# A change to a kernel

A Trainium2 kernel in raw Bass. Each change is traced through the code before it is run; then its result is given, and at the end why.

## The inputs

From the reference program:

~~~python
D_MODEL = 2048
BATCH = 1
SEQ = 256
DEPTH = 1
CHUNK = 64
N_MIXERS = 2
EPS = 1e-6
GLA_HEADS = 4
GLA_KEY_WIDTH = D_MODEL // 2
GLA_VAL_WIDTH = D_MODEL
GLA_DK = GLA_KEY_WIDTH // GLA_HEADS
GLA_DV = GLA_VAL_WIDTH // GLA_HEADS
GLA_GATE_RANK = 16
GLA_GATE_TEMP = 16.0
GLA_IN_WIDTH = 2 * GLA_KEY_WIDTH + 2 * GLA_VAL_WIDTH + GLA_GATE_RANK
S5_WIDTH = D_MODEL // 2
S5_GROUP = 16
S5_GROUPS = S5_WIDTH // S5_GROUP
S5_STATE = 64
S5_DT_MIN = 1e-3
S5_DT_MAX = 1e-1
S5_EIG_CLIP = -1e-4
MLP_HIDDEN = 4 * D_MODEL
N_HEADS = 8
HEAD_DIM = 128
ATTN_W = N_HEADS * HEAD_DIM
MOBA_BLOCK = 256
MOBA_TOPK = 3
MOBA_QCHUNK = 64
N_BUCKETS = 32
MAX_DISTANCE = 128
LRU_W = D_MODEL // 2
LRU_BLOCKS = 8
LRU_BW = LRU_W // LRU_BLOCKS
LRU_CONV = 4
LRU_C = 8.0
SC_W = D_MODEL // 2
SC_CONV = 3
D_FF = 4 * D_MODEL
N_BRANCH = 3
IN_SPLITS = (ATTN_W, ATTN_W, ATTN_W, LRU_W, LRU_W, SC_W, SC_W, SC_W, N_BRANCH * D_MODEL)
N_IN = sum(IN_SPLITS)
_drawn_inputs = setup_inputs
def setup_inputs(seed=0):
    out = dict(first_inputs(seed))
    for name, value in second_inputs(seed + 1).items():
        if name != "x":
            out[name + "_2"] = value
    return out
def setup_inputs(seed=0):
    import zlib
    import numpy as np
    out = dict(_drawn_inputs(seed))
    spreads = {}
    factors = {'gla_o_norm': 5.062,
     'mlp_norm': 2.989,
     'norm_mix_g_2': 2.793,
     'gate_b_2': 8.0,
     'rel_table_2': 6.578,
     'lru_ba_2': 64.0,
     'lru_bx_2': 28.693,
     'norm_mlp_g_2': 11.793,
     'final_g_2': 7.798,
     'lru_conv_b_2': 7.747}
    for name, (base, spread) in spreads.items():
        noise = np.random.default_rng([zlib.crc32(name.encode()), seed]).standard_normal(out[name].shape)
        drawn = base * np.exp(spread * noise) if base else spread * noise
        out[name] = __import__('jax').numpy.asarray(drawn.astype(out[name].dtype))
    for name, factor in factors.items():
        out[name] = (out[name] * factor).astype(out[name].dtype)
    return out
~~~

## The kernel

This version passes the check below. Parts that the changes do not touch are left out, as marked.

~~~python
from contextlib import ExitStack, contextmanager
import numpy as np
import concourse.bass as bass
from concourse import mybir
F32 = mybir.dt.float32
F32R = mybir.dt.float32r
ALU = mybir.AluOpType
ACT = mybir.ActivationFunctionType
AX_X = mybir.AxisListType.X
P = 128
T = 256
TT = T // P
D = 2048
KT = D // P
NB = 256
UK = 4
SLOTS = 4
PAIRS = KT // 2
EPS = 1e-6
HEADS, DK, DV, CHUNK = 4, 256, 512, 64
NCH = T // CHUNK
KEYW, VALW, RANK, TEMP = 1024, 2048, 16, 16.0
# ... lines 23 to 29 left out
BW = 3 * P
# ... lines 31 to 41 left out
PAIR0 = {"x1": 0, "gr": 8, "xm1": 16, "h1": 24, "x2": 56, "ya": 64, "yb": 64, "yc": 68, "mix": 72,
         "xm2": 80, "h2": 88}
FINAL0 = PAIR0["h2"] + 32
FUN0 = {"gr": 0, "br": 8, "gate": 12}
ROWS = {}
# ... lines 47 to 50 left out
    ROWS[_n] = (_r, _k)
    _r += _k
ROWS_A = _r
# ... lines 54 to 56 left out
    ROWS[_n] = (_r, _k)
    _r += _k
ROWS_B = _r - P
CHUNK_PAIRS = [(0, 1), (0, 2), (0, 3), (1, 2), (1, 3), (2, 3)]
class Steps:
    def __init__(self, eng, sem):
        self.eng, self.sem, self.n, self.count = eng, sem, 0, 0
    def done(self, ins):
        ins.then_inc(self.sem, 1)
        self.n, self.count = self.n + 1, self.count + 1
        self.eng.wait_ge(self.sem, self.n)
# ... lines 68 to 85 left out
def build(nc, a, out, scratch):
    ctx = ExitStack()
    top = [4352]
    def at(name, shape, dt=F32, offset=None):
        size = -(-int(np.prod(shape[1:])) * 4 // 32) * 32
        if offset is None:
            offset = top[0]
            top[0] += size
        return nc.alloc_sbuf_tensor_at(name, shape, dt, offset=offset)
    KB = 1024
    raw = at("raw", [P, SLOTS, UK, NB])
    wsp = at("wsp", [P, SLOTS, UK, 2, NB], F32R)
    xs = at("xs", [P, KT, 2, T], F32R)
    arena_h = top[0]
    hs = at("hs", [P, KT, 2, T], F32R)
    xres = at("xres", [P, KT, T])
# ... lines 102 to 106 left out
    arena_m = top[0]
    mn = at("mn", [P, LKT, T])
    xtok = at("xtok", [P, TT, D], offset=arena_z)
    vtok = at("vtok", [P, TT, VALW], offset=arena_z)
    kT = at("kT", [P, 8, T], offset=arena_z + 16 * KB)
# ... lines 112 to 132 left out
    ytok = at("ytok", [P, TT, D], offset=arena_z)
    corr = at("corr", [P, 2, 2, T])
    z = at("z", [P, 2, T])
    h = at("h", [P, 2, T])
    fo = at("fo", [P, 2, T])
    xpad = at("xpad", [P, 2, T + CONV - 1])
    sq = at("sq", [P, 2, 2, T])
    ssq = at("ssq", [P, 2, 2, T])
    rstd = at("rstd", [P, T])
# ... lines 142 to 147 stand in the diff
    ones = at("ones", [P, P])
    cst = at("cst", [P, 2])
    gmix = at("gmix", [P, KT])
    c8 = at("c8", [P, LKT])
    lam_t = at("lam_t", [P, 3, LKT])
    segm = at("segm", [P, LKT, T], offset=arena_g)
    dec = at("dec", [P, 6, LKT])
    btot = at("btot", [P, NCH, LKT])
    glow = at("glow", [RANK, T], offset=arena_g + 12 * KB)
# ... lines 157 to 166 left out
    acc = psum("acc", [P, 2, 2, 2, T])
    flat = [psum(f"misc{i}", [P, 2 * T]) for i in range(4)]
    M = [m[:].rearrange("p (a b) -> p a b", a=2) for m in flat]
    def sem(name):
        return ctx.enter_context(nc.semaphore(name))
    raw_landed = [sem(f"raw_landed{i}") for i in range(SLOTS)]
    hi_done, lo_done, unit_used = sem("hi_done"), sem("lo_done"), sem("unit_used")
    corr_ready, main_read = sem("corr_ready"), sem("main_read")
    value_ready, hi_ready, split_done = sem("value_ready"), sem("hi_ready"), sem("split_done")
    f_in, f_out = sem("f_in"), sem("f_out")
    sq_ready, ssq_done, norm_mm = sem("sq_ready"), sem("ssq_done"), sem("norm_mm")
    std_done, rstd_done, ssq_clear = sem("std_done"), sem("rstd_done"), sem("ssq_clear")
    x_landed = [sem(f"x_landed{q}") for q in range(4)]
    par_landed, wg_landed, tab_landed = sem("par_landed"), sem("wg_landed"), sem("tab_landed")
    const_done, zero_done, table_ready = sem("const_done"), sem("zero_done"), sem("table_ready")
    gain_landed, par_mm, par_done, x_mm = sem("gain_landed"), sem("par_mm"), sem("par_done"), sem("x_mm")
    bias_mm, bias_copied, bias_out, skew_landed = (sem("bias_mm"), sem("bias_copied"),
                                                   sem("bias_out"), sem("skew_landed"))
    bias_free = sem("bias_free")
    wg_hi, wg_ready, glow_mm, glow_corr, glow_done = (sem("wg_hi"), sem("wg_ready"), sem("glow_mm"),
# ... lines 187 to 193 stand in the diff
                                                  sem("o_mm"), sem("o_copied"))
    osum_done, onorm_mm, ostd_done = sem("osum_done"), sem("onorm_mm"), sem("ostd_done")
    qk_mm, attn_max, attn_exp, attn_ready = (sem("qk_mm"), sem("attn_max"), sem("attn_exp"),
                                             sem("attn_ready"))
    at_mm, at_copied, pv_mm, ya_hi, ya_done = (sem("at_mm"), sem("at_copied"), sem("pv_mm"),
                                               sem("ya_hi"), sem("ya_done"))
    qkv_ready, xc_ready, wax_landed = sem("qkv_ready"), sem("xc_ready"), sem("wax_landed")
    ga_mm, gx_mm, ga_act, gx_act = sem("ga_mm"), sem("gx_mm"), sem("ga_act"), sem("gx_act")
    lru_v, lru_s, lru_done, lam_in, lam_out = (sem("lru_v"), sem("lru_s"), sem("lru_done"),
                                               sem("lam_in"), sem("lam_out"))
    y_mm, y_copied, y_scaled, out_done = sem("y_mm"), sem("y_copied"), sem("y_scaled"), sem("out_done")
    act_steps, dve_steps, pool_steps = sem("act_steps"), sem("dve_steps"), sem("pool_steps")
    def prm(name, j=0, n=1):
        r = ROWS[name][0] + j
        return par[:, bass.ds(r, n)] if not isinstance(r, int) else par[:, r:r + n]
# ... lines 209 to 222 left out
        go(up, 0, 0, first=True)
# ... lines 224 to 263 left out
    def _(sp):
        def load(w, row, col, rnd, slot, free=False):
            src = w[bass.ds(row, UK * P), bass.ds(col, NB)].rearrange("(t p) n -> p t n", p=P)
            if not free and not (isinstance(rnd, int) and rnd == 0):
                sp.wait_ge(lo_done, SLOTS * (rnd - 1) + slot + 1)
            sp.dma_start(raw[:, slot], src).then_inc(raw_landed[slot], 16)
        def loop(lo, hi, _):
            return sp.Fori(lo, hi)
# ... lines 272 to 288 stand in the diff
        straight_walk(GLA_A + ["go"], straight)
        def up(c, i, b, rnd, g, first=False):
            block_load(w_up[0], c * D + i * NB, rnd)
        def down(c, i, b, rnd, g, last=False):
            for u in range(4):
                load(w_up[1], c * D + UK * P * u, i * NB, rnd, u)
        w_up = (a["mlp_w_up"], a["mlp_w_down"])
        mlp_walk(loop, "m1", up, down)
        sp.wait_ge(bias_out, 16)
        sp.wait_ge(o_mm, HEADS)
        for hd in range(AH):
            src = scratch[hd * P * BW + P - 1:hd * P * BW + P - 1 + P * (BW - 1)]
            sp.dma_start(skew[:, hd], src.rearrange("(p n) -> p n", n=BW - 1)[:, 0:T]).then_inc(skew_landed, 16)
        def straight2(name, i, b, rnd, g):
            w, col = w_cols[name]
            block_load(a[w], col + i * NB, rnd)
            if (name, i) == ("k", 0):
                sp.wait_ge(unit_used, SLOTS * ROUND0["q"])
                for k, g in enumerate(("lru_wa_2", "lru_wx_2")):
                    sp.dma_start(wax[:, k], a[g].rearrange("g p n -> p g n")).then_inc(wax_landed, 16)
# ... lines 309 to 322 left out
        for j in range(TT):
            for half in range(2):
                sp.wait_ge(y_scaled, 2 * j + half + 1)
                sp.dma_start(out[j * P:(j + 1) * P, half * 1024:half * 1024 + 1024],
                             ytok[:, j, half * 1024:half * 1024 + 1024]).then_inc(out_done, 16)
        sp.wait_ge(out_done, 64)
    @block.gpsimd
    def _(pool):
        own = Steps(pool, pool_steps)
        own.done(pool.memset(ident[:], 0.0))
        pool.affine_select(out=ident[:], in_=ident[:], compare_op=ALU.not_equal, fill=1.0, base=0,
                           pattern=[[-1, P]], channel_multiplier=1).then_inc(const_done, 1)
        pool.memset(ones[:], 1.0).then_inc(const_done, 1)
        pool.memset(cst[:, 0:1], EPS).then_inc(const_done, 1)
        pool.memset(cst[:, 1:2], 1.0).then_inc(const_done, 1)
        for norm in range(5):
# ... lines 339 to 354 stand in the diff
                pool.memset(xpad[:], 0.0).then_inc(zero_done, 1)
                own.done(pool.memset(segm[:], 1.0))
                first = segm[:].rearrange("p k (c s) -> p k c s", s=CHUNK)[:, :, :, 0:1]
                pool.memset(first, 0.0).then_inc(zero_done, 1)
                pool.wait_ge(zero_done, 3)
# ... lines 360 to 364 left out
    def _(pe):
        def loop(lo, hi, _):
            return pe.Fori(lo, hi)
        def gemm(b, units, g, x, ready, k0=0, tokens_out=False, mid=None, before=None, mid_unit=2):
            if not (isinstance(b, int) and b < 2):
                pe.wait_ge(main_read, b - 1)
            for u, (rnd, slot) in enumerate(units):
                if before:
                    before(u)
                pe.wait_ge(lo_done, SLOTS * rnd + slot + 1)
                for s, v in ready(u):
                    pe.wait_ge(s, v)
                for t in range(UK):
                    k = UK * u + t
                    start, stop = k == 0, (u == len(units) - 1 and t == UK - 1)
                    for j in range(2):
                        cols = slice(j * P, j * P + P)
                        if tokens_out:
                            pe.matmul(acc[:, g, j], x[:, k0 + k, 0, cols], wsp[:, slot, t], start=start,
                                      stop=False, skip_group_check=True)
                            ins = pe.matmul(acc[:, g, j, 1], x[:, k0 + k, 1, cols], wsp[:, slot, t, 0],
                                            start=False, stop=stop, skip_group_check=True)
                        else:
                            pe.matmul(acc[:, g, j], wsp[:, slot, t, 0, cols], x[:, k0 + k], start=start,
                                      stop=False, skip_group_check=True)
                            ins = pe.matmul(acc[:, g, j, 1], wsp[:, slot, t, 1, cols], x[:, k0 + k, 0],
                                            start=False, stop=stop, skip_group_check=True)
                ins.then_inc(unit_used, 1)
                if mid and u == mid_unit:
# ... lines 394 to 401 stand in the diff
                        ins = pe.matmul(M[0][:, k], ones[:], ssq[:, k, j], start=(j == 0), stop=(j == 1),
                                        skip_group_check=True)
                ins.then_inc(norm_mm, 1)
            return run
        def split_upto(base):
            return lambda u: [(split_done, base + 2 * (u + 1))]
        pe.wait_ge(const_done, 2)
# ... lines 409 to 429 stand in the diff
                if i:
                    pe.wait_ge(bias_copied, i)
                else:
                    pe.wait_ge(gate_min, 2)
                    pe.wait_ge(gate_abs, 2)
# ... lines 435 to 453 stand in the diff
                    pe.wait_ge(gate_abs, 1)
                for f in range(4):
                    ft = 4 * (i - 2) + f
                    ins = pe.matmul(M[2 + f // 2][:, f % 2], wgu[:, ft * P:(ft + 1) * P], glow[:],
                                    start=True, stop=True, skip_group_check=True)
# ... lines 459 to 477 left out
            if 2 <= step <= 5:
# ... lines 479 to 485 left out
                for dv in range(4):
# ... lines 487 to 489 left out
                    ins = pe.matmul(M[2 + dv // 2][:, dv % 2, P:T], vtok[:, 1, vals], scores_sb[:, hd % 2, 1, P:T],
                                    start=False, stop=True, skip_group_check=True)
                ins.then_inc(o_mm, 1)
            if 3 <= step <= 6:
                hd = step - 3
                pe.wait_ge(osum_done, hd + 1)
                if hd:
                    pe.wait_ge(ostd_done, hd)
                for j in range(2):
                    ins = pe.matmul(M[0][:, 0], ones[:], osq[:, j], start=(j == 0), stop=(j == 1),
# ... lines 500 to 506 stand in the diff
        straight_walk(GLA_A, straight)
        def out_proj(name, x, base):
            r0, b0 = ROUND0[name], BLOCK0[name]
            with pe.Fori(0, 4) as p:
                for g in range(2):
                    gemm(b0 + 2 * p + g, units_of(r0 + 2 * p + g, 0, 4), g, x, split_upto(base))
        out_proj("go", hs, PAIR0["gr"])
        def mlp(name, x_base, h_base, norm_no, final):
            def up(c, i, b, rnd, g, first=False):
                gemm(b, units_of(rnd, 0, 4), g, xs, split_upto(x_base),
                     mid=norm(norm_no) if first and g == 0 else None)
            def down(c, i, b, rnd, g, last=False):
                gemm(b, units_of(rnd, 0, 4), g, hs, split_upto(h_base + 8 * c))
                if last and final:
                    y_transpose(i)
            mlp_walk(loop, name, up, down)
# ... lines 523 to 529 stand in the diff
                for j in range(TT):
                    ins = pe.transpose(M[1][:, j, t * P:(t + 1) * P], h[:, t, j * P:(j + 1) * P], ident[:])
            ins.then_inc(y_mm, 1)
        mlp("m1", PAIR0["xm1"], PAIR0["h1"], 1, False)
        def hooks2(name, i):
            if (name, i) == ("k", 0):
                pe.wait_ge(rstd_done, 4)
                for j in range(TT):
                    ins = pe.transpose(M[2][:, j, 0:P], rstd[:, j * P:(j + 1) * P], ident[:])
                ins.then_inc(rcol_mm, 1)
# ... lines 540 to 543 left out
            if s < AH:
# ... lines 545 to 548 left out
                pe.matmul(flat[1][:, P:BW], q2[:, s, P:T], k2[:, s, :], start=True, stop=True,
                          skip_group_check=True).then_inc(qk_mm, 1)
# ... lines 551 to 557 left out
            if 2 <= s <= AH + 1:
# ... lines 559 to 562 left out
                pe.matmul(M[3][:, 0], v2[:, 0, hd * AD:(hd + 1) * AD], attnT[:, 0:T], start=True, stop=False,
                          skip_group_check=True)
                pe.matmul(M[3][:, 0, P:T], v2[:, 1, hd * AD:(hd + 1) * AD], attnT[:, T:BW], start=False,
                          stop=True, skip_group_check=True).then_inc(pv_mm, 1)
            if 4 <= s < 12:
# ... lines 568 to 572 left out
                elif li:
                    pe.wait_ge(gx_act, li)
                for j in range(2):
                    ins = pe.matmul(M[0][:, j], wax[:, kind, 2 * li + j], xc[:, 2 * li + j], start=True, stop=True,
                                    skip_group_check=True)
                ins.then_inc(gx_mm if kind else ga_mm, 1)
        def straight2(name, i, b, rnd, g):
            mid = norm(2, two=True) if (name, i) == ("q", 0) else None
# ... lines 581 to 583 left out
        def mix(j, n, b, rnd, first, units, g):
            if j % 2 == 0:
                gemm(b, units_of(rnd, first, units), g, xs, lambda u: [])
            else:
                x, k0 = ((hs, 0), (hs, LKT), (ycs, 0))[j // 2]
                gemm(b, units_of(rnd, first, units), g, x,
                     lambda u: [(split_done, PAIR0["mix"])] + ([(ya_done, AH)] if j == 1 else []), k0=k0)
        mix_walk(loop, mix)
# ... lines 592 to 598 stand in the diff
                                stop=(k == 1), skip_group_check=True)
        ins.then_inc(norm_mm, 1)
    def look_ahead(rnd, first, n):
        return units_of(rnd + 1, first, n)
    def is_past_end(rnd):
        return isinstance(rnd, int) and rnd >= ROUNDS
    @block.scalar
    def _(act):
        own = Steps(act, act_steps)
# ... lines 608 to 610 left out
        def split_hi(rnd, slot):
            if is_past_end(rnd):
                return
            act.wait_ge(raw_landed[slot], 16 * (rnd + 1))
            if not (isinstance(rnd, int) and rnd == 0):
                act.wait_ge(unit_used, SLOTS * (rnd - 1) + slot + 1)
            act.activation(wsp[:, slot, :, 0], raw[:, slot], ACT.Copy).then_inc(hi_done, 1)
        def evac(b, rnd, first, n, g):
            ahead = look_ahead(rnd, first, n)
            for r, s in ahead[:-1]:
                split_hi(r, s)
            r, s = units_of(rnd, first, n)[-1]
            act.wait_ge(unit_used, SLOTS * r + s + 1)
# ... lines 624 to 634 stand in the diff
                    ins = act.activation(sq[:, 1, j], kt_of(xres, 2 * i + j), ACT.Square, scale=prm(gain, 2 * i + j))
            ins.then_inc(sq_ready, 1)
        def function(no, func, biases=None):
            act.wait_ge(f_in, no + 1)
            if biases is None:
                act.activation(fo[:], z[:], func).then_inc(f_out, 1)
            else:
                for j in range(2):
                    ins = act.activation(fo[:, j], z[:, j], func, bias=biases[j])
                ins.then_inc(f_out, 1)
        def std(n):
            act.wait_ge(norm_mm, n + 1)
            act.activation(rtmp[:], M[0][:, 0], ACT.Sqrt, scale=1.0 / D, bias=cst[:, 0:1]).then_inc(std_done, 1)
            if n == 2:
# ... lines 649 to 660 stand in the diff
                act.activation(bias_rows[:, i], flat[3][:, 0:BW], ACT.Copy).then_inc(bias_copied, 1)
            if (name, i) == ("gq", 0):
                act.wait_ge(bias_copied, AH)
                act.dma_start(scratch.rearrange("(h p n) -> p h n", h=AH, p=P), bias_rows[:]).then_inc(bias_out, 16)
            if (name, i) == ("gk", 0):
                act.wait_ge(wg_landed, 32)
                act.wait_ge(zero_done, 1)
                act.activation(wgs[:, :, 0, 0:RANK], wg_raw[:], ACT.Copy).then_inc(wg_hi, 1)
            if (name, i) == ("gk", 1):
                act.wait_ge(glow_mm, 1)
                act.activation(fo[0:RANK, 0], M[1][0:RANK, 1], ACT.Copy).then_inc(glow_corr, 1)
# ... lines 672 to 680 left out
            if (name, i) == ("gv", 4):
                own.done(act.activation(lam_t[:, 0], prm("lru_lambda_2", 0, LKT), ACT.Abs))
                act.activation(lam_t[:, 1], lam_t[:, 0], ACT.Exp, scale=-1.0).then_inc(lam_in, 1)
            if (name, i) == ("gv", 0):
                act.wait_ge(gate_abs, 2)
                own.done(act.activation(lat[:], lat[:], ACT.Exp, scale=-1.0))
                act.activation(lat[:], lat[:], ACT.Ln, bias=cst[:, 1:2]).then_inc(gate_ln, 1)
            if (name, i) == ("gv", 3):
                act.wait_ge(suffix_done, 1)
                act.activation(lat[:], lat[:], ACT.Exp, scale=1.0 / TEMP).then_inc(suffix_exp, 1)
                act.wait_ge(dec_diff, 1)
                act.activation(dec[:], dec[:], ACT.Exp, scale=1.0 / TEMP).then_inc(dec_done, 1)
# ... lines 693 to 702 left out
            if 3 <= step <= 6:
                hd = step - 3
                act.wait_ge(onorm_mm, hd + 1)
                act.activation(rtmp[:], M[0][:, 0], ACT.Sqrt, scale=1.0 / DV, bias=cst[:, 0:1]).then_inc(ostd_done, 1)
            if 2 <= step <= 5:
                hd = step - 2
                act.wait_ge(o_mm, hd + 1)
                if hd:
                    act.wait_ge(onorm_mm, hd)
                for k in range(2):
                    act.activation(osb[:, 4 * hd + 2 * k:4 * hd + 2 * k + 2], M[2 + k], ACT.Copy)
# ... lines 714 to 722 stand in the diff
                    act.wait_ge(bias_out, 16)
                emit(PAIR0["gr"] + i, hs, i)
            gla_hooks(name, i)
        straight_walk(GLA_A, gla)
        def out_proj(name, pairs0, norm_no):
            with own.loop(0, 4, 0) as p:
                for g in range(2):
                    i = 2 * p + g
                    evac(BLOCK0[name] + i, ROUND0[name] + i, 0, 4, g)
# ... lines 732 to 749 left out
        def l2_hooks(name, i):
# ... lines 751 to 754 left out
            def weights():
                act.wait_ge(attn_max, s + 1)
                act.activation(attn[:, 0:P], attn[:, 0:P], ACT.Exp, bias=amax[:, 0:1], accum_out=asum[:, 0:1])
                act.activation(attn[:, P:BW], attn[:, P:BW], ACT.Exp, bias=amax[:, 1:2],
                               accum_out=asum[:, 1:2]).then_inc(attn_exp, 1)
            if 1 <= s <= AH:
# ... lines 761 to 763 left out
                act.activation(attnT[:], flat[2][:, 0:BW], ACT.Copy).then_inc(at_copied, 1)
            if 2 <= s <= AH + 1:
                act.wait_ge(pv_mm, s - 1)
                act.activation(hs[:, s - 2, 0], M[3][:, 0], ACT.Copy).then_inc(ya_hi, 1)
# ... lines 768 to 777 left out
            if 6 <= s <= 12 and s % 2 == 0:
                li = (s - 6) // 2
                act.wait_ge(lru_s, li + 1)
                act.activation(lru_u[:], lru_t[:], ACT.Sqrt, scale=-0.25).then_inc(lru_v, 1)
            if 4 <= s < 12 and s % 2:
# ... lines 783 to 789 left out
                ins.then_inc(gx_act, 1)
# ... lines 791 to 796 left out
                act.activation(gate_a[:], lru_a[:], ACT.Square).then_inc(lru_v, 1)
# ... lines 798 to 810 left out
        def mix(j, n, b, rnd, first, units, g):
            evac(b, rnd, first, units, g)
            if j % 2 == 0:
                function(FUN0["gate"] + 3 * n + j // 2, ACT.Sigmoid,
                         [prm("gate_b_2", (j // 2) * KT + 2 * n + k) for k in range(2)])
            if j == 5:
                emit(PAIR0["mix"] + n, mixs, n)
        mix_walk(loop, mix)
        out_proj("lo", PAIR0["xm2"], 3)
        def y_copy(i):
            if isinstance(i, int) and i == 0:
                return
# ... lines 823 to 829 stand in the diff
        y_copy(PAIRS)
        act.wait_ge(norm_mm, 5)
        act.activation(rcol[:], M[0][:, 0, 0:4:2], ACT.Sqrt, scale=1.0 / D, bias=cst[:, 0:1]).then_inc(std_done, 1)
    @block.vector
    def _(dve):
        own = Steps(dve, dve_steps)
        UP, DOWN, LASTD, MIX = 2, 2, 2, 8
        PER = {"up": UP, "down": DOWN, "chunk": 4 * UP + 4 * DOWN, "last": LASTD, "mix": MIX}
        def loop(lo, hi, kind):
            return own.loop(lo, hi, PER[kind])
        def split_lo(rnd, slot):
            if is_past_end(rnd):
                return
# ... lines 843 to 851 stand in the diff
        def last_split(rnd, first, n):
            split_lo(*look_ahead(rnd, first, n)[-1])
        def emit(pair_no, dst, i, src=h):
            dve.wait_ge(hi_ready, pair_no + 1)
            dve.tensor_tensor(pair(dst, i)[:, :, 1], src[:], pair(dst, i)[:, :, 0].bitcast(F32),
                              ALU.subtract).then_inc(split_done, 1)
            dve.wait_ge(split_done, pair_no + 1)
        def gained(i, gain):
            for j in range(2):
                g = gmix[:, bass.ds(2 * i + j, 1)] if gain == "gmix" else prm(gain, 2 * i + j)
                ins = dve.tensor_scalar(h[:, j], kt_of(xres, 2 * i + j), g, None, ALU.mult)
            ins.then_inc(value_ready, 1)
        def scaled(dst, factor=1.0):
            return dve.scalar_tensor_tensor(out=dst, in0=z[:], scalar=factor, in1=bc(rstd), op0=ALU.mult, op1=ALU.mult)
# ... lines 866 to 882 stand in the diff
            dve.tensor_copy(par[:, P:P + ROWS_B], M[3][:, 1, 0:ROWS_B]).then_inc(par_done, 1)
            dve.wait_ge(par_done, 2)
            dve.tensor_scalar(prm("lru_bx_2", 0, LKT), prm("lru_bx_2", 0, LKT), 0.5, None, ALU.mult)
            dve.tensor_tensor(gmix[:], prm("final_norm", 0, KT), prm("norm_mix_g_2", 0, KT), ALU.mult)
            own.done(dve.tensor_scalar(lam_t[:, 2], prm("lru_lambda_2", 0, LKT), -1.0, 0.0, ALU.mult, ALU.max))
        def softplus():
# ... lines 889 to 894 left out
            own.done(dve.tensor_scalar(e, s2, 1.0 / 15, 1.0 / 13, ALU.mult, ALU.add))
            for k in (11, 9, 7, 5, 3, 1):
                own.done(dve.tensor_tensor(e, e, s2, ALU.mult))
                own.done(dve.tensor_scalar(e, e, 1.0 / k, None, ALU.add))
            own.done(dve.tensor_tensor(e, e, s1, ALU.mult))
            own.done(dve.scalar_tensor_tensor(out=e, in0=e, scalar=2.0, in1=lam_t[:, 2], op0=ALU.mult, op1=ALU.add))
            dve.tensor_scalar(c8[:], e, -8.0, None, ALU.mult).then_inc(lam_out, 1)
        def gla_hooks(name, i):
# ... lines 903 to 909 stand in the diff
            if (name, i) == ("gk", 1):
# ... lines 911 to 918 stand in the diff
                    ins = dve.tensor_copy(tbc[:, hd], table[:, hd:hd + 1].to_broadcast([NBUCKET + 1, P]))
                ins.then_inc(table_ready, 1)
            if name == "gk" and i in (2, 3):
                dve.wait_ge(gate_abs, i - 1)
                for f in range(4):
                    ft = 4 * (i - 2) + f
                    ins = dve.tensor_scalar(mn[:, ft], M[2 + f // 2][:, f % 2], prm("gla_b_gate", ft), 0.0, ALU.add, ALU.min)
# ... lines 926 to 933 left out
            if (name, i) == ("gv", 3):
                by = [t[:].rearrange("p k (c s) -> p (k c) s", s=CHUNK) for t in (lat, mn)]
                n = LKT * NCH
                dve.tensor_tensor(by[0], by[1][:, :, CHUNK - 1:CHUNK].to_broadcast([P, n, CHUNK]), by[1],
                                  ALU.subtract).then_inc(suffix_done, 1)
# ... lines 939 to 958 left out
            if 3 <= step <= 6:
                hd = step - 3
                dve.wait_ge(ostd_done, hd + 1)
                own.done(dve.reciprocal(rres[:], rtmp[:]))
                own.done(dve.tensor_tensor(osb[:, 4 * hd:4 * hd + 4], osb[:, 4 * hd:4 * hd + 4], bc(rres, 4), ALU.mult))
            if 2 <= step <= 5:
                dve.wait_ge(o_copied, step - 1)
                dve.tensor_tensor(osq[:, 0:2], osq[:, 0:2], osq[:, 2:4], ALU.add).then_inc(osum_done, 1)
        def inv_rms(std_no):
            dve.wait_ge(std_done, std_no)
# ... lines 969 to 977 stand in the diff
                own.done(scaled(qT[:, 2 * i:2 * i + 2], DK ** -0.5))
            if name == "gv":
                for j in range(TT):
                    ins = dve.tensor_scalar(vtok[:, j, i * NB:(i + 1) * NB], z[:, j], rcol[:, j:j + 1], None, ALU.mult)
                own.done(ins)
            if name == "gr":
                scaled(z[:]).then_inc(f_in, 1)
# ... lines 985 to 991 left out
                dve.tensor_tensor(h[:], h[:], fo[:], ALU.mult).then_inc(value_ready, 1)
# ... lines 993 to 1009 left out
        def mlp(name, h_base, std_no, gain, pairs0):
            def up(c, i, b, rnd, g, first=False):
# ... lines 1012 to 1015 left out
                dve.scalar_tensor_tensor(out=z[:], in0=h[:], scalar=0.0, in1=h[:], op0=ALU.max,
                                         op1=ALU.mult).then_inc(value_ready, 1)
# ... lines 1018 to 1031 left out
        def l2_hooks(name, i):
# ... lines 1033 to 1054 left out
            if 2 <= s <= AH + 1:
                dve.wait_ge(ya_hi, s - 1)
                dve.tensor_tensor(hs[:, s - 2, 1], M[3][:, 0], hs[:, s - 2, 0].bitcast(F32),
                                  ALU.subtract).then_inc(ya_done, 1)
# ... lines 1059 to 1078 left out
        def conv(dst, j, width, weight, shift, bias=None):
            for k in range(width):
                src = xpad[:, j, shift + k:shift + k + T]
# ... lines 1082 to 1093 left out
        def second(name, i, b, rnd, g):
            take(b, rnd, 0, 4, g)
            if (name, i) == ("q", 0):
                dve.wait_ge(std_done, 3)
                own.done(dve.reciprocal(rres[:], rtmp[:]))
                own.done(dve.tensor_tensor(rstd[:], rres[:], rres[:], ALU.mult))
                dve.tensor_tensor(rstd[:], rstd[:], M[0][:, 1], ALU.mult).then_inc(rstd_done, 1)
                dve.wait_ge(std_done, 4)
                own.done(dve.reciprocal(rstd[:], rtmp[:]))
                dve.tensor_tensor(rstd[:], rstd[:], rres[:], ALU.mult).then_inc(rstd_done, 1)
                dve.wait_ge(rstd_done, 4)
            if name in ("q", "k"):
                scaled(pair(q2 if name == "q" else k2, i)).then_inc(qkv_ready, 1)
# ... lines 1107 to 1113 stand in the diff
                ins.then_inc(qkv_ready, 1)
                dve.wait_ge(qkv_ready, 9 + i)
            if name == "xr":
                if i == 0:
                    dve.wait_ge(zero_done, 2)
                own.done(scaled(xpad[:, :, CONV - 1:]))
# ... lines 1120 to 1133 left out
            if name == "br":
                scaled(z[:]).then_inc(f_in, 1)
                dve.wait_ge(f_out, FUN0["br"] + i + 1)
                dve.tensor_tensor(h[:], fo[:], pair(xc, i), ALU.mult).then_inc(value_ready, 1)
            if name == "scb":
                own.done(scaled(z[:]))
                dve.tensor_tensor(h[:], z[:], pair(cc, i), ALU.mult).then_inc(value_ready, 1)
# ... lines 1141 to 1147 left out
        def mix(j, n, b, rnd, first, units, g):
# ... lines 1149 to 1152 left out
            if j % 2 == 0:
                scaled(z[:]).then_inc(f_in, 1)
            elif branch == 0:
                own.done(dve.tensor_tensor(h[:], z[:], fo[:], ALU.mult))
            else:
                own.done(dve.tensor_tensor(z[:], z[:], fo[:], ALU.mult))
                ins = dve.tensor_tensor(h[:], h[:], z[:], ALU.add)
                if branch == 2:
                    ins.then_inc(value_ready, 1)
# ... lines 1162 to 1169 left out
        dve.wait_ge(std_done, 6)
        own.done(dve.reciprocal(rcol[:], rcol[:]))
        dve.wait_ge(y_copied, PAIRS)
        for j in range(TT):
            for half in range(2):
                part = ytok[:, j, half * 1024:half * 1024 + 1024]
                dve.tensor_scalar(part, part, rcol[:, j:j + 1], None, ALU.mult).then_inc(y_scaled, 1)
# ... lines 1177 to 1181 left out
def kernel(**inputs):
# ... lines 1183 to 1200 left out
    scratch = nc.dram_tensor("bias_scratch", (AH * P * BW,), F32, kind="Internal").ap()
# ... lines 1202 to 1205 left out
~~~

## The check

Each version is built for the chip and then run in the instruction-level simulator with its race detector on. The run must end, and the outputs must be finite and agree with the reference within bounds. A version can fail by a data race, a semaphore race, a deadlock, NaN or inf, wrong values, a read of memory that it has not written, or a refusal by the build. The simulator fills memory that was never written with NaN and refuses most reads of bytes that still belong to an earlier tile.

## Change 1, to the kernel above

~~~diff
--- before.py
+++ after.py
@@ -142,6 +142,8 @@
     rres = at("rres", [P, T])
     rtmp = at("rtmp", [P, T])
     rcol = at("rcol", [P, TT])
+    xsum = at("xsum", [P, TT])
+    xsquare = at("xsquare", [P, D], offset=arena_m)
     par = at("par", [P, 2 * P])
     stage = at("stage", [P, 2, P], offset=arena_g + 13 * KB)
     ident = at("ident", [P, P])
@@ -187,7 +189,8 @@
                                                       sem("glow_corr"), sem("glow_done"))
     gate_mm, gate_abs, gate_min, gate_ln = (sem("gate_mm"), sem("gate_abs"), sem("gate_min"),
                                             sem("gate_ln"))
-    rcol_mm, rcol_done = sem("rcol_mm"), sem("rcol_done")
+    rcol_mm = sem("rcol_mm")
+    x_kept, diag_ready = sem("x_kept"), sem("diag_ready")
     suffix_done, suffix_exp, dec_diff, dec_done = (sem("suffix_done"), sem("suffix_exp"),
                                                    sem("dec_diff"), sem("dec_done"))
     kd_ready, sc_mm, sc_copied, o_mm, o_copied = (sem("kd_ready"), sem("sc_mm"), sem("sc_copied"),
@@ -272,17 +275,23 @@
         def block_load(w, col, rnd):
             for u in range(4):
                 load(w, UK * P * u, col, rnd, u)
+        def parameters(names):
+            for name in names:
+                r, k = ROWS[name]
+                sp.dma_start(stage[r % P:r % P + k, r // P], a[name].rearrange("(r p) -> r p", p=P)).then_inc(par_landed, 16)
         for q in range(4):
             cols = slice(q * UK * P, (q + 1) * UK * P)
             sp.dma_start(xtok[:, :, cols], a["x"][:, cols].rearrange("(j p) n -> p j n", p=P)).then_inc(x_landed[q], 16)
-        block_load(a["gla_w_in"], KEYW, 0)
+            load(a["gla_w_in"], UK * P * q, KEYW, 0, q)
         sp.dma_start(wg_raw[:], a["gla_w_in"][:, 2 * KEYW + 2 * VALW:].rearrange("(t p) n -> p t n", p=P)
                      ).then_inc(wg_landed, 16)
+        others = list(ROWS)[1:]
+        for u in range(4):
+            load(a["gla_w_in"], UK * P * u, KEYW + NB, 1, u)
+            parameters(others[4 * u:4 * u + 4])
         sp.dma_start(wgu[:], a["gla_w_gate_up"]).then_inc(wg_landed, 16)
-        for name, (r, k) in list(ROWS.items())[1:]:
-            sp.dma_start(stage[r % P:r % P + k, r // P], a[name].rearrange("(r p) -> r p", p=P)).then_inc(par_landed, 16)
         def straight(name, i, b, rnd, g):
-            if (name, i) == ("gk", 0):
+            if name == "gk" and i < 2:
                 return
             w, col = w_cols[name]
             block_load(a[w], col + i * NB, rnd)
@@ -339,16 +348,16 @@
             two = norm == 2
             if norm:
                 pool.wait_ge(norm_mm, norm)
-            own.done(pool.memset(ssq[:], 0.0))
-            with pool.Fori(0, PAIRS) as i:
-                pool.wait_ge(sq_ready, 8 * norm + i + 1)
-                if norm:
-                    pool.wait_ge(ssq_done, 8 * norm + i)
-                else:
-                    pool.wait_ge(ssq_done, i)
-                for k in range(1 + two):
-                    ins = pool.tensor_tensor(ssq[:, k], ssq[:, k], sq[:, k], ALU.add)
-                ins.then_inc(ssq_done, 1)
+                own.done(pool.memset(ssq[:], 0.0))
+                with pool.Fori(0, PAIRS) as i:
+                    pool.wait_ge(sq_ready, 8 * (norm - 1) + i + 1)
+                    if norm > 1:
+                        pool.wait_ge(ssq_done, 8 * (norm - 1) + i)
+                    else:
+                        pool.wait_ge(ssq_done, i)
+                    for k in range(1 + two):
+                        ins = pool.tensor_tensor(ssq[:, k], ssq[:, k], sq[:, k], ALU.add)
+                    ins.then_inc(ssq_done, 1)
             if norm == 0:
                 pool.memset(wgs[:].bitcast(F32), 0.0).then_inc(zero_done, 1)
                 own.done(pool.memset(table[:], NEG))
@@ -394,8 +403,8 @@
                     mid()
         def norm(n, two=False):
             def run():
-                pe.wait_ge(ssq_done, 8 * (n + 1))
-                for s, v in {0: [], 1: [(ostd_done, HEADS)], 2: [(std_done, 2)], 3: [(gx_act, 4)]}[n]:
+                pe.wait_ge(ssq_done, 8 * n)
+                for s, v in {1: [(ostd_done, HEADS)], 2: [(std_done, 2)], 3: [(gx_act, 4)]}[n]:
                     pe.wait_ge(s, v)
                 for k in range(1 + two):
                     for j in range(2):
@@ -409,21 +418,32 @@
         pe.wait_ge(gain_landed, 16)
         pe.transpose(M[3][:, 0, 0:KT], stage[0:KT, 0], ident[0:KT, 0:KT]).then_inc(par_mm, 1)
         def inputs(u):
-            for i in ((0, 1, 2, 3, 4), (5, 6), (7,), ())[u]:
+            for i in ((0, 1, 2, 3, 4, 5), (6, 7), (), ())[u]:
                 if i % 2 == 0:
                     pe.wait_ge(x_landed[i // 2], 16)
-                if i >= 3:
-                    pe.wait_ge(value_ready, i - 2)
+                if i == 3:
+                    pe.wait_ge(par_done, 1)
+                if i >= 4:
+                    pe.wait_ge(split_done, i - 3)
+                    if i % 2 == 0:
+                        pe.wait_ge(x_kept, i // 2 - 1)
                 for t in range(2):
                     for j in range(TT):
                         k = 2 * i + t
-                        ins = pe.transpose(M[i % 3][:, t, j * P:(j + 1) * P], xtok[:, j, k * P:(k + 1) * P], ident[:])
+                        ins = pe.transpose(M[i % 4][:, t, j * P:(j + 1) * P], xtok[:, j, k * P:(k + 1) * P], ident[:])
                 ins.then_inc(x_mm, 1)
-            if u == 3:
-                pe.wait_ge(par_landed, 16 * (len(ROWS) - 1))
-                pe.wait_ge(par_done, 1)
-                pe.transpose(M[3][:, 0, 0:ROWS_A], stage[0:ROWS_A, 0], ident[0:ROWS_A, 0:ROWS_A])
-                pe.transpose(M[3][:, 1, 0:ROWS_B], stage[0:ROWS_B, 1], ident[0:ROWS_B, 0:ROWS_B]).then_inc(par_mm, 1)
+        def first_norm():
+            pe.wait_ge(diag_ready, 1)
+            pe.wait_ge(x_kept, 4)
+            pe.wait_ge(const_done, 2)
+            for j in range(TT):
+                ins = pe.matmul(M[0][:, 0, j * P:(j + 1) * P], ones[:], h[:, 0, j * P:(j + 1) * P], start=True, stop=True,
+                                skip_group_check=True)
+            ins.then_inc(norm_mm, 1)
+            pe.wait_ge(par_landed, 16 * (len(ROWS) - 1))
+            pe.wait_ge(split_done, PAIRS)
+            pe.transpose(M[3][:, 0, 0:ROWS_A], stage[0:ROWS_A, 0], ident[0:ROWS_A, 0:ROWS_A])
+            pe.transpose(M[3][:, 1, 0:ROWS_B], stage[0:ROWS_B, 1], ident[0:ROWS_B, 0:ROWS_B]).then_inc(par_mm, 1)
         def hooks(name, i):
             if name == "gv":
                 pe.wait_ge(table_ready, 1)
@@ -435,19 +455,13 @@
                 pe.matmul(flat[3][:, 0:BW], tbc[:, i], onehot[:], start=True, stop=True).then_inc(bias_mm, 1)
             if (name, i) == ("gk", 1):
                 pe.wait_ge(wg_ready, 1)
-                pe.wait_ge(std_done, 1)
                 for k in range(KT):
                     pe.matmul(M[1], wgs[:, k, 0], xs[:, k], start=(k == 0), stop=False, skip_group_check=True)
                     ins = pe.matmul(M[1][:, 1], wgs[:, k, 1], xs[:, k, 0], start=False, stop=(k == KT - 1),
                                     skip_group_check=True)
                 ins.then_inc(glow_mm, 1)
-                pe.wait_ge(rstd_done, 1)
-                for j in range(TT):
-                    ins = pe.transpose(M[2][:, j, 0:P], rstd[:, j * P:(j + 1) * P], ident[:])
-                ins.then_inc(rcol_mm, 1)
             if name == "gk" and i in (2, 3):
                 pe.wait_ge(glow_done, 1)
-                pe.wait_ge(rcol_done, 1)
                 pe.wait_ge(par_done, 2)
                 if i == 3:
                     pe.wait_ge(gate_min, 1)
@@ -500,7 +514,8 @@
                                     skip_group_check=True)
                 ins.then_inc(onorm_mm, 1)
         def straight(name, i, b, rnd, g):
-            mid, before = (norm(0), inputs) if (name, i) == ("gk", 0) else (None, None)
+            mid = first_norm if (name, i) == ("gk", 1) else None
+            before = inputs if (name, i) == ("gk", 0) else None
             gemm(b, units_of(rnd, 0, 4), g, xs, split_upto(PAIR0["x1"]), tokens_out=(name == "gv"), mid=mid,
                  before=before, mid_unit=3)
             hooks(name, i)
@@ -523,7 +538,7 @@
         def y_transpose(i):
             if isinstance(i, int) and i == 0:
                 return
-            pe.wait_ge(value_ready, FINAL0 + i)
+            pe.wait_ge(value_ready, FINAL0 - PAIRS + i)
             if not (isinstance(i, int) and i == 1):
                 pe.wait_ge(y_copied, i - 1)
             for t in range(2):
@@ -592,7 +607,7 @@
         out_proj("lo", mixs, PAIR0["mix"])
         mlp("m2", PAIR0["xm2"], PAIR0["h2"], 3, True)
         y_transpose(PAIRS)
-        pe.wait_ge(ssq_done, 40)
+        pe.wait_ge(ssq_done, 32)
         for j in range(TT):
             for k in range(2):
                 ins = pe.matmul(M[0][:, 0, 2 * j:2 * j + 2], ssq[:, 0, k, j * P:(j + 1) * P], ones[:, 0:2], start=(k == 0),
@@ -624,11 +639,11 @@
             act.activation(corr[:, g], acc[:, g, :, 1], ACT.Copy).then_inc(corr_ready, 1)
             split_hi(*ahead[-1])
         def emit(pair_no, dst, i, src=h):
-            act.wait_ge(value_ready, pair_no + 1)
+            act.wait_ge(value_ready, pair_no + 1 - PAIRS)
             act.activation(pair(dst, i)[:, :, 0], src[:], ACT.Copy).then_inc(hi_ready, 1)
         def squares(n, i, gain=None):
-            if not (n == 0 and isinstance(i, int) and i == 0):
-                act.wait_ge(ssq_done, 8 * n + i)
+            if not (n == 1 and isinstance(i, int) and i == 0):
+                act.wait_ge(ssq_done, 8 * (n - 1) + i)
             ins = act.activation(sq[:, 0], pair(xres, i), ACT.Square)
             if gain:
                 for j in range(2):
@@ -649,12 +664,31 @@
                 act.wait_ge(rstd_done, 3)
                 act.activation(rtmp[:], rstd[:], ACT.Sqrt, scale=1.0 / D, bias=cst[:, 0:1]).then_inc(std_done, 1)
         act.dma_start(stage[0:KT, 0], a["gla_norm"].rearrange("(r p) -> r p", p=P)).then_inc(gain_landed, 16)
+        act.wait_ge(par_done, 1)
         for i in range(PAIRS):
-            emit(PAIR0["x1"] + i, xs, i, src=(h, fo)[i % 2])
-            squares(0, i)
+            act.wait_ge(x_mm, i + 1)
+            for j in range(2):
+                ins = act.activation(xs[:, 2 * i + j, 0], M[i % 4][:, j], ACT.Copy, scale=prm("gla_norm", 2 * i + j))
+            if i % 2 == 1:
+                ins = act.activation(xres[:, 2 * i:2 * i + 2], M[i % 4], ACT.Copy)
+            ins.then_inc(hi_ready, 1)
             if i % 2 == 1:
                 split_hi(0, i // 2)
         act.wait_ge(const_done, 4)
+        def first_evac(g):
+            def token_squares(j):
+                for q in range(4):
+                    act.wait_ge(x_landed[q], 16)
+                own.done(act.activation(xsquare[:], xtok[:, j], ACT.Square, accum_out=xsum[:, j:j + 1]))
+            split_hi(1, 0)
+            split_hi(1, 1)
+            token_squares(0)
+            split_hi(1, 2)
+            token_squares(1)
+            split_hi(1, 3)
+            act.activation(rcol[:], xsum[:], ACT.Sqrt, scale=1.0 / D, bias=cst[:, 0:1]).then_inc(std_done, 1)
+            act.wait_ge(unit_used, SLOTS)
+            act.activation(corr[:, g], acc[:, g, :, 1], ACT.Copy).then_inc(corr_ready, 1)
         def gla_hooks(name, i):
             if name == "gv":
                 act.wait_ge(bias_mm, i + 1)
@@ -714,9 +748,10 @@
                     ins = act.activation(osq[:, 2 * k:2 * k + 2], M[2 + k], ACT.Square)
                 ins.then_inc(o_copied, 1)
         def gla(name, i, b, rnd, g):
-            evac(b, rnd, 0, 4, g)
             if (name, i) == ("gk", 0):
-                std(0)
+                first_evac(g)
+            else:
+                evac(b, rnd, 0, 4, g)
             if name == "gr":
                 function(FUN0["gr"] + i, ACT.Sigmoid)
                 if i == 0:
@@ -823,7 +858,7 @@
             act.wait_ge(y_mm, i)
             act.activation(ytok[:, :, bass.ds(NB * (i - 1), NB)], M[1], ACT.Copy).then_inc(y_copied, 1)
         def to_output(i):
-            act.wait_ge(value_ready, FINAL0 + i + 1)
+            act.wait_ge(value_ready, FINAL0 + i + 1 - PAIRS)
             squares(4, i)
             y_copy(i)
         mlp("m2", PAIR0["h2"], 3, to_output)
@@ -843,9 +878,11 @@
             dve.wait_ge(hi_done, SLOTS * rnd + slot + 1)
             dve.tensor_tensor(wsp[:, slot, :, 1], raw[:, slot], wsp[:, slot, :, 0].bitcast(F32),
                               ALU.subtract).then_inc(lo_done, 1)
-        def take(b, rnd, first, n, g):
+        def take(b, rnd, first, n, g, then=None):
             for r, s in look_ahead(rnd, first, n)[:-1]:
                 split_lo(r, s)
+            if then:
+                then()
             dve.wait_ge(corr_ready, b + 1)
             dve.tensor_tensor(z[:], acc[:, g, :, 0], corr[:, g], ALU.add).then_inc(main_read, 1)
             dve.wait_ge(main_read, b + 1)
@@ -866,17 +903,34 @@
         dve.wait_ge(par_mm, 1)
         dve.tensor_copy(par[:, 0:KT], M[3][:, 0, 0:KT]).then_inc(par_done, 1)
         dve.wait_ge(par_done, 1)
-        for i in range(PAIRS + 1):
-            if i < PAIRS:
-                dve.wait_ge(x_mm, i + 1)
-                dve.tensor_copy(xres[:, 2 * i:2 * i + 2], M[i % 3])
-                for j in range(2):
-                    ins = dve.tensor_scalar((h, fo)[i % 2][:, j], M[i % 3][:, j], prm("gla_norm", 2 * i + j), None, ALU.mult)
-                ins.then_inc(value_ready, 1)
-            if i:
-                emit(PAIR0["x1"] + i - 1, xs, i - 1, src=(h, fo)[(i - 1) % 2])
-            if i and i % 2 == 0:
-                split_lo(0, i // 2 - 1)
+        for i in range(PAIRS):
+            dve.wait_ge(hi_ready, i + 1)
+            for j in range(2):
+                ins = dve.scalar_tensor_tensor(out=xs[:, 2 * i + j, 1], in0=M[i % 4][:, j], scalar=prm("gla_norm", 2 * i + j),
+                                               in1=xs[:, 2 * i + j, 0].bitcast(F32), op0=ALU.mult, op1=ALU.subtract)
+            ins.then_inc(split_done, 1)
+            if i % 2 == 0:
+                dve.tensor_copy(xres[:, 2 * i:2 * i + 2], M[i % 4]).then_inc(x_kept, 1)
+            else:
+                split_lo(0, i // 2)
+        def first_take(g):
+            for u in range(4):
+                split_lo(1, u)
+            dve.wait_ge(std_done, 1)
+            own.done(dve.reciprocal(rcol[:], rcol[:]))
+            dve.wait_ge(const_done, 1)
+            for j in range(TT):
+                ins = dve.tensor_scalar(h[:, 0, j * P:(j + 1) * P], ident[:], rcol[:, j:j + 1], None, ALU.mult)
+            ins.then_inc(diag_ready, 1)
+            dve.wait_ge(corr_ready, 1)
+            dve.tensor_tensor(z[:], acc[:, g, :, 0], corr[:, g], ALU.add).then_inc(main_read, 1)
+            dve.wait_ge(main_read, 1)
+        def first_keys():
+            dve.wait_ge(norm_mm, 1)
+            dve.tensor_copy(rstd[:], M[0][:, 0]).then_inc(rstd_done, 1)
+            dve.wait_ge(rstd_done, 1)
+            own.done(scaled(kT[:, 0:2]))
+            parameters()
         def parameters():
             dve.wait_ge(par_mm, 2)
             dve.tensor_copy(par[:, KT:ROWS_A], M[3][:, 0, KT:ROWS_A])
@@ -903,7 +957,6 @@
             if (name, i) == ("gv", 5):
                 softplus()
             if (name, i) == ("gk", 0):
-                parameters()
                 dve.wait_ge(wg_hi, 1)
                 dve.tensor_tensor(wgs[:, :, 1, 0:RANK], wg_raw[:], wgs[:, :, 0, 0:RANK].bitcast(F32),
                                   ALU.subtract).then_inc(wg_ready, 1)
@@ -911,8 +964,6 @@
                 dve.wait_ge(glow_corr, 1)
                 own.done(dve.tensor_tensor(glow[:], M[1][0:RANK, 0], fo[0:RANK, 0], ALU.add))
                 dve.tensor_tensor(glow[:], glow[:], rstd[0:RANK], ALU.mult).then_inc(glow_done, 1)
-                dve.wait_ge(rcol_mm, 1)
-                dve.tensor_copy(rcol[:], M[2][:, :, 0]).then_inc(rcol_done, 1)
                 dve.wait_ge(tab_landed, 32)
                 dve.wait_ge(glow_mm, 1)
                 for hd in range(AH):
@@ -969,9 +1020,11 @@
             dve.reciprocal(rstd[:], rtmp[:]).then_inc(rstd_done, 1)
             dve.wait_ge(rstd_done, std_no)
         def gla(name, i, b, rnd, g):
-            take(b, rnd, 0, 4, g)
             if (name, i) == ("gk", 0):
-                inv_rms(1)
+                first_take(g)
+                gla_hooks(name, i)
+                return
+            take(b, rnd, 0, 4, g, first_keys if (name, i) == ("gk", 1) else None)
             if name == "gk":
                 own.done(scaled(kT[:, 2 * i:2 * i + 2]))
             if name == "gq":
@@ -1107,7 +1160,7 @@
                 dve.wait_ge(qkv_ready, i + 1 + (4 if name == "k" else 0))
             if name == "v":
                 if i == 0:
-                    dve.wait_ge(rcol_mm, 2)
+                    dve.wait_ge(rcol_mm, 1)
                     own.done(dve.tensor_copy(rcol[:], M[2][:, :, 0]))
                 for j in range(TT):
                     ins = dve.tensor_scalar(v2[:, j, i * NB:(i + 1) * NB], z[:, j], rcol[:, j:j + 1], None, ALU.mult)
~~~

### Trace

1. Hunks in order.
- Allocation: adds `xsum` [P,2] and `xsquare` [P,D], the latter at `arena_m`, aliasing `mn` (both 8 KiB).
- Semaphores: drops `rcol_done`, adds `x_kept`, `diag_ready`.
- SP: round 0 interleaved with x loads; round 1 and parameters issued up front, `wgu` last.
- Pool: norm 0 loop removed; `ssq_done`, `sq_ready` shift by 8.
- PE `norm`: waits `8*n`.
- PE `inputs`: `M[i % 4]`, new waits; new `first_norm` writes M[0], M[3].
- PE gk1 hook: loses `std_done`, `rstd_done`, `rcol_done` waits and the M[2] transposes.
- PE `straight`: `first_norm` as mid of gk1.
- `value_ready` waits shift by PAIRS; final `ssq_done` 32.
- ACT: input loop reads M, writes `xs` hi and `xres`; `first_evac` writes `xsquare`, `xsum`, `rcol`.
- DVE: input loop, `first_take`, `first_keys`, `take(then=)`; `rcol_mm` wait 1.

2. Shifted counts. The eight `value_ready` increments of the input loop are gone and every printed waiter subtracts 8: the first `emit` (pair 8) waits 1. `hi_ready` and `split_done` still receive 8. `squares(1,0)` waits `ssq_done` 0, Pool waits `sq_ready` 1 and `ssq_done` 0; `norm(1)` waits 8; the last group ends at 32. `norm_mm` 1 comes from `first_norm`, `std_done` 1 from `first_evac`, `rstd_done` 1 from `first_keys`, `rcol_mm` 1 from `hooks2`. All agree. Waiters in left-out lines cannot be checked.

3. PSUM banks in the input loop. Each `misc` is 512 fp32, one bank. The Trainium skill, "PSUM — Partial Sum Buffer", states that two engines on one bank and quadrant collide, reads included. ACT reads M[i%4] and its last instruction increments `hi_ready`; DVE waits `hi_ready` i+1 before its reads. For odd i the `xres` copy carries the increment, so both readers are serial. PE reuse: i=3 overwrites M[3] after `par_done` 1. i=4 waits `split_done` 1 and `x_kept` 1 (copy of i=0). i=5 waits `split_done` 2. i=6 waits 3 and `x_kept` 2 (i=2). i=7 waits 4. ACT's next read of a bank follows `x_mm`, hence those waits. Each reuse is covered.

4. Deadlock in gk0? u=0 needs `lo_done` 1 (after DVE i=1) and `split_done` 2; u=2 needs `split_done` 6, transposed at u=0; u=3 needs 8, with i=6,7 issued at u=1. `split_hi(1,s)` waits `unit_used` s+1 and `raw_landed` 32; the round 1 load waits `lo_done` s+1. `first_take` gives `lo_done` 5..8, then `diag_ready`, then `main_read` 1. In gk1, ACT's `split_hi(2,0..2)` needs `unit_used` 5..7, DVE splits those, then `first_keys` waits `norm_mm` 1, raised by the mid after u=3, whose waits (`diag_ready`, `x_kept` 4, `const_done` 2, `par_landed`, `split_done` 8) are all reachable. No cycle appears.

5. Parameter loads. `others[0:16]` is loaded, while PE waits `16 * (len(ROWS) - 1)`. If ROWS had more than 17 entries this would hang; the list is left out. Printed names suggest about fifteen, which settles nothing. Does a parameter DMA hit `stage[0:KT, 0]` while the first transpose reads it? They write rows from KT upward, and they follow the `lo_done` 1 wait in any case.

6. `wgu` and `wg_landed`. Both increments remain; ACT waits the full 32 in the gk0 hook. SP issues `wgu` after `lo_done` 4, which does not depend on that hook. Closed by the full count.

7. `token_squares`. Reads `xtok` after all four `x_landed`. `xsquare` is written twice with `own.done` between. `mn` is first written at gk2 after `gate_abs`, an ACT increment later than those completed writes. `xsum` is written through `accum_out` like `asum`; the Sqrt follows `own.done`. `cst` is behind `const_done` 4. Who overwrites `xtok`? `kT` sits at arena_z + 16 KiB, just past its 16 KiB; `vtok` is written at gv, after DVE's `std_done` 1 wait. `qT`'s offset is left out, but its write also follows that wait.

8. `first_take` and `first_norm`. `rcol[p,j]` = 1/rms of token jP+p; `h[:,0,jP+c]` = ident·rcol is diagonal; ones.T times it puts rcol of token jP+c on every partition. Both matmuls use `start=True` in one bank on disjoint columns, nothing accumulates, and only bits are cleared, so both halves stay readable. M[0]'s last readers are i=4, covered by `x_kept` 4. M[3]'s last reader is DVE i=7, covered by `split_done` 8. `rcol` stays valid for gv with no writer before `hooks2`.

9. `z` across `first_keys`. Block 0's `z` is written in `first_take`, self-waited on `main_read` 1; the gk0 hook does not touch it. `first_keys` reads it under `own.done(scaled(kT[:, 0:2]))` before the block 1 add. Order is right.

10. M[0] and M[3] afterwards. DVE reads M[0] after `norm_mm` 1 while PE transposes into M[3], another bank. PE's gk2 hook writes M[2], M[3] after `glow_done` 1 and `par_done` 2, both later on DVE than the M[0] and M[3] reads. M[2]'s last reader (i=6, `x_kept` 4) was waited. The dropped `rcol_done` wait guarded a read that no longer exists.

11. gk1 hook on M[1] without `std_done` 1. Last readers are i=5, covered by `split_done` 8. `xs` is complete by the same wait; `wg_ready` stays. The write of `fo[0:RANK,0]` now has no earlier user.

12. `xres` odd pairs by ACT are covered by `hi_ready`; even pairs by DVE by `x_kept`, and later readers are far behind chains through PE's `x_kept` 4 wait. Does `ssq` need the removed memset? Norm 1 clears it itself after `norm_mm` 1. Pool's norm 0 memsets (`wgs`, `table`, `xpad`, `segm`) now run at once, having lost the `sq_ready` waits. `segm` covers arena_g 0..8 KiB, below `glow` (12) and `stage` (13). Offsets of `wgs` and `table` are left out; an alias with `xtok` cannot be seen.

13. Operand legality. ACT's `Copy` with a pointer `scale` into float32r, source PSUM: the Trainium skill, "ScalarE activation tables", notes Copy gets special operand handling but does not say whether a pointer scale is refused. The DVE `scalar_tensor_tensor` has one PSUM tensor input, an SBUF pointer scalar and SBUF `in1`, all from partition 0, which meets the one-PSUM-input rule. hi = round(x·g), lo = x·g − hi, the same split. `par[:, 0:KT]` is read after `par_done` 1 on both engines; `parameters()` writes columns from KT on, after those reads completed. `xsum` adds 32 bytes.

14. Same-engine neighbours. `reciprocal` to `tensor_scalar` has `own.done`; the `rstd` copy is self-waited. `h` is next written at gr, after DVE's `norm_mm` 1 wait. `first_evac` reads `acc` g=0 after `unit_used` 4, and DVE reads it after `corr_ready` 1.

15. Weighing. No printed line leads to a fault. The riskiest new access is PE's reuse of M[i%4], closed by `pe.wait_ge(split_done, i - 3)` with `pe.wait_ge(x_kept, i // 2 - 1)`. Open: ROWS length, aliases of the earlier Pool memsets, the scaled Copy. The forecast is a pass.

Verdict before the run: it passes the check (chance of passing: 66 in 100).

### Result

The version passed the check. It also gave the right result on a Trainium2 chip.

## Why change 1 passed

A near version failed with a data race:

~~~text
PsumBankConflict: PSUM bank conflict (core 0): Activation READ(misc0) and the earlier DVE READ(misc0) both use PSUM bank 4, partitions 0-31, and nothing orders them: the earlier instruction is DVE instruction #2 and engine Activation is only synchronized with DVE instructions through #1.
Prior Instruction I-14321 : DVE TensorCopy wait:S[x_mm]>=1 out=[dt.float32@xres_53_set:[[4096, 128], [1, 512]]] in=[dt.float32@misc0_set:[[512, 128], [1, 512]]]  update:S[x_kept_even]++1
[cut]
~~~

From that version to this one (the hunks that bear on the fault; 4 others are left out):

~~~diff
--- before.py
+++ after.py
@@ -441,5 +442,5 @@
             ins.then_inc(norm_mm, 1)
             pe.wait_ge(par_landed, 16 * (len(ROWS) - 1))
-            pe.wait_ge(x_kept_odd, 4)
+            pe.wait_ge(split_done, PAIRS)
             pe.transpose(M[3][:, 0, 0:ROWS_A], stage[0:ROWS_A, 0], ident[0:ROWS_A, 0:ROWS_A])
             pe.transpose(M[3][:, 1, 0:ROWS_B], stage[0:ROWS_B, 1], ident[0:ROWS_B, 0:ROWS_B]).then_inc(par_mm, 1)
@@ -669,7 +670,8 @@
             for j in range(2):
                 ins = act.activation(xs[:, 2 * i + j, 0], M[i % 4][:, j], ACT.Copy, scale=prm("gla_norm", 2 * i + j))
+            if i % 2 == 1:
+                ins = act.activation(xres[:, 2 * i:2 * i + 2], M[i % 4], ACT.Copy)
             ins.then_inc(hi_ready, 1)
             if i % 2 == 1:
-                act.activation(xres[:, 2 * i:2 * i + 2], M[i % 4], ACT.Copy).then_inc(x_kept_odd, 1)
                 split_hi(0, i // 2)
         act.wait_ge(const_done, 4)
@@ -903,7 +905,4 @@
         dve.wait_ge(par_done, 1)
         for i in range(PAIRS):
-            dve.wait_ge(x_mm, i + 1)
-            if i % 2 == 0:
-                dve.tensor_copy(xres[:, 2 * i:2 * i + 2], M[i % 4]).then_inc(x_kept_even, 1)
             dve.wait_ge(hi_ready, i + 1)
             for j in range(2):
~~~

The weakest place is the input loop, where ScalarE and VectorE both read the same bank `M[i % 4]`. The Trainium skill, "PSUM — Partial Sum Buffer", states that two engines on one bank and quadrant collide even when both only read; the message enforces that rule.

The near version ran `dve.tensor_copy(xres[:, 2 * i:2 * i + 2], M[i % 4])` behind `dve.wait_ge(x_mm, i + 1)` alone. ScalarE waits on the same `x_mm` count, so at i=0 both read `misc0` unordered. That copy is the message's `I-14321`, with `wait:S[x_mm]>=1`. The Activation read is likely a scaled Copy into `xs`. ScalarE's `par_done` wait reaches only the earlier `par` copy, likely the "#1" of the message.

In the passing version every VectorE read of the bank in the input loop follows `dve.wait_ge(hi_ready, i + 1)`, and the even copy sits after it. For odd i, ScalarE's `xres` copy is issued before `ins.then_inc(hi_ready, 1)` and carries the increment. In the near version that copy came after the increment and could overlap VectorE's `scalar_tensor_tensor` on the same bank (not run; the message stops at i=0). The chip run of the passing version gave the right result.

The trace in hindsight. Step 3 decided it: it named the read-against-read bank rule and closed it with `hi_ready`. Step 15 ranked PE's reuse of the bank as riskiest, while the near version broke at the ScalarE and VectorE reads. Step 5 says the parameter DMAs "write rows from KT upward"; names with `r // P` = 1 land in `stage[:, 1]` from row 0, apart from `stage[0:KT, 0]` by plane, so the closure stands. Step 1 is wrong in one detail: the `rcol_done` wait was dropped from the hook for `gk` blocks 2 and 3, not from the gk1 hook; step 10 still closes it, because the read it guarded is gone. Steps 2, 5, 7, 12 and 14 rested partly on left-out lines. The simulator pass and the chip result settle the open doubts for this run: ROWS length, aliases of the earlier Pool memsets, and the Copy with a pointer `scale`.

To carry over. When a change lets ScalarE and VectorE both read a PSUM bank after one TensorE semaphore, check that one engine's first read comes behind a wait that covers the other engine's last read of that bank, such as a wait on an increment carried by that read; a shared wait on the producer does not order the two readers.
